# A change to a kernel

A Trainium2 kernel in raw Bass. Each change is traced through the code before it is run; then its result is given, and at the end why.

## The inputs

From the reference program:

~~~python
D_MODEL = 1024
BATCH = 1
SEQ = 256
DEPTH = 2
HEAD_DIM = 64
GROUP_W = D_MODEL // 4
MIX_W = 4 * GROUP_W
DIFF_HEADS = GROUP_W // HEAD_DIM
DIFF_QK_DIM = HEAD_DIM // 2
CONV_W = GROUP_W
CONV_KERNEL = 31
GMLP_HEADS = GROUP_W // HEAD_DIM
GMLP_W = GROUP_W
CHUNK = 128
FOX_HEADS = GROUP_W // HEAD_DIM
FOX_W = GROUP_W
D_FF = ((8 * D_MODEL // 3 + 127) // 128) * 128
Q_BLOCK = 128
N_MOD = 9
EPS = 1e-6
NEG_INF = -1e30
DIFF_Q0 = 0
DIFF_K0 = DIFF_Q0 + DIFF_HEADS * 2 * DIFF_QK_DIM
DIFF_V0 = DIFF_K0 + DIFF_HEADS * 2 * DIFF_QK_DIM
CONV0 = DIFF_V0 + DIFF_HEADS * HEAD_DIM
GMLP0 = CONV0 + 2 * CONV_W
FOX_Q0 = GMLP0 + 2 * GMLP_W
FOX_K0 = FOX_Q0 + FOX_W
FOX_V0 = FOX_K0 + FOX_W
FOX_F0 = FOX_V0 + FOX_W
IN_COLS = FOX_F0 + FOX_HEADS
DIL_GROUPS = ((128, 1), (512, 4), (2048, 16))
HEADS_PER_DIL_GROUP = 4
N_HEADS_A = HEADS_PER_DIL_GROUP * len(DIL_GROUPS)
N_HEADS_B = 6
N_HEADS_C = 6
N_HEADS = N_HEADS_A + N_HEADS_B + N_HEADS_C
MIX_WIDTH = N_HEADS * HEAD_DIM
def setup_inputs(seed=0):
    out = dict(first_inputs(seed))
    for name, value in second_inputs(seed + 1).items():
        if name != "x":
            out[name + "_2"] = value
    return out
def setup_inputs(seed=0):
    import zlib
    import numpy as np
    out = dict(_drawn_inputs(seed))
    spreads = {}
    factors = {'diff_qk_g': 7.763,
     'diff_out_g': 5.028,
     'conv_b': 7.022,
     'conv_norm_g': 5.49,
     'conv_norm_b': 8.0,
     'gmlp_norm_g': 8.0,
     'gmlp_norm_b': 8.0,
     'gmlp_bs': 3.074,
     'fox_qk_g': 8.0}
    for name, (base, spread) in spreads.items():
        noise = np.random.default_rng([zlib.crc32(name.encode()), seed]).standard_normal(out[name].shape)
        drawn = base * np.exp(spread * noise) if base else spread * noise
        out[name] = jnp.asarray(drawn.astype(out[name].dtype))
    for name, factor in factors.items():
        out[name] = (out[name] * factor).astype(out[name].dtype)
    return out
~~~

## The kernel

This version passes the check below. Parts that the changes do not touch are left out, as marked.

~~~python
from contextlib import ExitStack
import math
import numpy as np
import concourse.bass as bass
from concourse import mybir
F32 = mybir.dt.float32
F32R = mybir.dt.float32r
ALU = mybir.AluOpType
ACT = mybir.ActivationFunctionType
AX = mybir.AxisListType
P = 128
D = 1024
S = 256
L = 2
KT = D // P
# ... lines 16 to 20 left out
MOD_TILES = 9 * KT
# ... lines 22 to 24 left out
RING = 4
# ... lines 26 to 28 left out
R_ADA_B, R_NORM_G, R_CONV_B, R_CONV_G, R_CONV_NB = 0, 72, 96, 98, 100
# ... lines 30 to 33 left out
O_BS = O_WST + 512
O_GG = O_BS + 256
# ... lines 36 to 40 left out
    at, parts = {}, []
    def put(name, a):
        at[name] = sum(p.shape[1] for p in parts)
# ... lines 44 to 55 left out
    cos, sin = np.ones((P, S)), np.zeros((P, S))
    for base in (0, 64):
        for half in (0, 8):
# ... lines 59 to 71 left out
    before = (k < q).astype(np.float32)
    before = np.concatenate([before[:P, :], before[P:, P:]], axis=1)
# ... lines 74 to 93 left out
        self.part, self.layer, self.count = "pre", None, {}
    def layers(self, block):
        for layer in range(L):
# ... lines 97 to 99 left out
        self.layer = None
# ... lines 101 to 103 left out
        self.part, self.count = part, {}
# ... lines 105 to 107 left out
    def step(self, mark=None, sem=None, by=1):
        s = sem or self.own
        self.count[s.name] = self.count.get(s.name, 0) + by
        if mark:
            self.plan.marks[self.part, mark] = (s.name, self.part, self.count[s.name])
        return by
# ... lines 114 to 119 left out
    def at(self, mark=None):
        if mark is None:
            return self._value(self.own.name, self.part, self.count.get(self.own.name, 0))
        if not self.old.marks:
            return 1
        for part in PARTS[PARTS.index(self.part)::-1]:
            if (part, mark) in self.old.marks:
                return self._value(*self.old.marks[part, mark])
        raise KeyError(mark)
    def _chunks(self, phase, n, one, two):
        layer = self.layer or 0
# ... lines 131 to 133 left out
    def freed(self, phase, i, before=False):
        return self._chunks(phase, (START[phase] + i) // RING + (1 if before else 2),
                            CHUNKS["one"] // RING, CHUNKS["two"] // RING)
    def arrived(self, phase, i):
        n = START[phase] + i
        y = 2 if phase in TWO else 0
        loads = n // RING + 1 + (y if phase in TWO and n >= START["y"] else 0)
        return 16 * self._chunks(phase, loads, CHUNKS["one"] // RING, CHUNKS["two"] // RING + y)
# ... lines 142 to 151 left out
FF_PARTS = ((0, 6), (6, 6), (12, 5), (17, 5))
DN_PARTS = ((0, 8), (8, 8), (16, 8), (24, 8))
assert sum(n for _, n in FF_PARTS) == FT
# ... lines 155 to 177 left out
Z_UNITS = (("ca", (0, 1), 768, False), ("cg", (2, 3), 1024, False), ("dq", (4,), 0, False), ("dk", (5,), 256, False),
# ... lines 179 to 182 left out
ROTARY = Z2_ORDER[:10]
BEFORE_HEADS = 13
Z2_UNITS = tuple((i, (2 * p, 2 * p + 1) if p < 2 else (p + 2,), 256 * i, 12 <= i < 18) for p, i in enumerate(Z2_ORDER))
# ... lines 186 to 188 left out
Z2_BETWEEN = between_heads()
AFTER_F2, AFTER_DN = ("f1", "z2 0"), ("z2 1", "final")
def slot_of(phase, i):
    return (START[phase] + i) % RING
# ... lines 193 to 209 left out
        self.name, self.kind, self.maps, self.out_tile, self.half = name, kind, maps, out_tile, half
# ... lines 211 to 213 left out
HEADS_TWO = [Head(f"a{j}", "soft", [(4 * g + j, (4 * g + j) // 2, (4 * g + j) // 2, f"window{g}") for g in range(3)],
                  j // 2, j % 2) for j in range(4)]
# ... lines 216 to 224 left out
def place_heads(heads):
    n = {"two banks": 0, "four banks": 0, "stick banks": 0, "tp": 0, "pb": 0, "ps": 0}
    banks = {"two banks": (2, 3), "four banks": (2, 3, 0, 1), "stick banks": (2, 3, 4, 5), "pb": (4, 5)}
    last = {}
    def take(kind, size, frees):
# ... lines 230 to 233 left out
        before = last.get((kind, i))
        last[kind, i] = frees
# ... lines 236 to 256 left out
def build(nc, dram, out, at, old):
    plan = Plan()
    with ExitStack() as ctx:
# ... lines 260 to 263 left out
        bank = ctx.enter_context(nc.psum_tensor("bank", [P, 8, 512], F32))
# ... lines 265 to 268 left out
        hn, hn_lo = sb("hn", KT, S, dtype=F32R), sb("hn_lo", KT, S, dtype=F32R)
        square, square_sum = sb("square", 2, S), sb("square_sum", S)
        rstd = sb("rstd", S)
# ... lines 272 to 276 left out
        norm2 = sb("norm2", 40)
        stat = sb("stat", 4, 16)
        small = sb("small", 64)
# ... lines 280 to 286 left out
        def view(start, *dims):
            n = int(np.prod(dims))
            assert start + n <= ARENA
            v = arena[:, start:start + n]
            names = " ".join(f"d{i}" for i in range(len(dims)))
            if len(dims) == 1:
                return v
            return v.rearrange(f"p ({names}) -> p {names}", **{f"d{i}": d for i, d in enumerate(dims[1:], 1)})
# ... lines 295 to 326 left out
        q2 = view(0, 24, S)
        k2 = view(6144, 12, S)
        v2 = view(9216, 2, MIXW2)
        gates = view(12288, 24, S)
        o2_hi, o2_lo = rounded("o2_hi", 18432, KT, S), rounded("o2_lo", 0, KT, S)
        merged_parts = rounded("merged_parts", 2048, 2, KT, S)
# ... lines 333 to 338 stand in the diff
        ident, ones = tab("ident"), tab("ones")
# ... lines 340 to 345 stand in the diff
        silu_done, relu_done = sem("silu_done"), sem("relu_done")
        parts_done = sem("parts_done")
        weights_rounded, weights_split = sem("weights_rounded"), sem("weights_split")
        weights_free = [sem(f"weights_free_{i}") for i in range(RING)]
        weights_in = [sem(f"weights_in_{i}") for i in range(RING)]
# ... lines 351 to 367 left out
        def _(sp):
# ... lines 369 to 387 left out
            for l in range(L):
                for r, name in ((R_ADA_B, "ada_b"), (R_CONV_B, "conv_b"), (R_CONV_G, "conv_norm_g"),
                                (R_CONV_NB, "conv_norm_b")):
                    src = dram[name][l].rearrange("(k p) -> k p", p=P)
# ... lines 392 to 517 left out
        def _(pe):
# ... lines 519 to 619 left out
            def merged_product(i):
                q, outs = split_slot("wo", i), [bank[:, 2 * (i % 2) + c, 0:S] for c in range(2)]
                for half in range(2):
# ... lines 623 to 635 left out
                    last.then_inc(weights_used, eng.step(f"used wo {i}" if half else f"half used wo {i}", weights_used))
            def norm_sum(n):
                pe.wait_ge(vector_done, eng.at(f"added {n} 5"))
                mm(norm_total, ones, square_sum[:], start=True, stop=False)
                for k in (6, 7):
# ... lines 641 to 646 stand in the diff
                for j in range(4):
                    js = slice(j * P, (j + 1) * P)
                    last = mm(bank[:, 7, col + j:col + j + 1], ada_acc[:, n % 2, js], ones[:, 0:1], start=True, stop=True)
# ... lines 650 to 669 left out
            def ada_turn(c):
                pe.wait_ge(scalar_done, eng.at(f"ada row {c}"))
                col = ada_column(c)
# ... lines 673 to 690 left out
            def ffn(s, layer, following):
                for p in range(PAIRS):
                    for r in range(2):
                        b = bank[:, 2 * (p % 2) + r].rearrange("p (c s) -> p c s", c=2)
                        free = ((silu_done, f"{s} hi {p - 2}") if r else (parts_done, f"{s} gated {p - 2}"),)
                        product(s + "in", (2 * p + r,), (b[:, 0], b[:, 1]), first=s if p == r == 0 else None,
                                free=free if p >= 2 else ())
# ... lines 698 to 709 left out
            def scores(hd, q, k, maps=(0, 1)):
                for m, (qi, ki, _, _) in enumerate(hd.maps):
                    if m not in maps:
                        continue
                    sbk, free = hd.sb[m]
# ... lines 715 to 727 left out
            def turned(hd, q, k, tile):
# ... lines 729 to 737 left out
                for m in range(len(hd.pb)):
                    pb, free = hd.pb[m]
# ... lines 740 to 744 left out
            def outputs(heads, i, v, tt):
# ... lines 746 to 750 left out
                for m in range(n):
                    for hd in pair:
                        pe.wait_ge(scalar_done, eng.at(f"copied {hd.name} {m}"))
                    for late in range(2):
                        for hd in pair:
                            rows = slice(64 * hd.half, 64 * hd.half + 64)
                            col = hd.maps[m][2] * P + 64 * hd.half
# ... lines 758 to 762 left out
            def attention(heads, q_of, tile, tt, filler, scored=0):
                for i in range(len(heads) + STEPS_AFTER):
                    if scored <= i < len(heads):
                        scores(heads[i], *q_of(heads[i])[:2])
                    filler(i, 0)
                    if i < len(heads) and len(heads[i].maps) == 3:
                        scores(heads[i], *q_of(heads[i])[:2], maps=(2,))
                    filler(i, 1)
                    due = [j for j, hd in enumerate(heads) if j + lag(heads, j) + 1 == i and hd.half]
                    for j in due:
                        if len(heads[j].ps) == 3:
                            outputs(heads, j, q_of(heads[j])[2], tt)
                    for j, hd in enumerate(heads):
                        if j + lag(heads, j) == i:
                            turned(hd, *q_of(hd)[:2], tile)
                    for j in due:
                        if len(heads[j].ps) < 3:
                            outputs(heads, j, q_of(heads[j])[2], tt)
            for layer in eng.layers("one"):
# ... lines 782 to 791 left out
                def z_unit(i):
                    name, chunks, _, tm = Z_UNITS[i]
                    b = bank[:, i % 4].rearrange("p (c s) -> p c s", c=2)
                    product("z", chunks, (b[:, 0], b[:, 1]), token_major=tm,
                            first="z" if i == 0 else None,
                            free=(z_free[name],) if name in z_free else ())
# ... lines 798 to 831 left out
                def between(i, rest):
# ... lines 833 to 847 left out
                    if i == 10:
                        pe.wait_ge(scalar_done, eng.at("od rstd"))
                        mixed_product(0, MIX_EARLY, {4: "mix parts 4", 2: "mix parts 2"})
                attention(HEADS_ONE, lambda hd: (qd, kd, vd) if hd.kind == "diff" else (qf, kf, vf),
                          tile1, turned1, between, scored=1)
                mixed_product(0, (0, 1, 6, 7), {0: "mix parts 0", 6: "heads d0 2", 7: "heads d0 3"})
                for i in range(1, 4):
                    mixed_product(i)
# ... lines 856 to 874 stand in the diff
                def filler(i, rest):
                    for p, half in Z2_BETWEEN[i][1:] if rest else Z2_BETWEEN[i][:1]:
                        z2_unit(p, (half,))
                    if not rest:
# ... lines 879 to 885 stand in the diff
                    q = split_slot("y", i)
                    half_ready("y", i, 0)
                    if i >= 2:
# ... lines 889 to 896 stand in the diff
                            ws = slice(c * P, (c + 1) * P)
                            for k in range(k0, k0 + nk):
                                if c == 0 and k == 4:
                                    half_ready("y", i, 1)
                                last = terms(b[:, c], w_hi[:, q, k, ws], w_lo[:, q, k, ws], o2_hi[:, k], o2_lo[:, k],
                                             False, k == k0, k == k0 + nk - 1)
                                if c == 1 and k == 3:
                                    last.then_inc(weights_used, eng.step(f"half used y {i}", weights_used))
                        if br == 1:
                            last.then_inc(tensor_done, eng.step(f"y {i}"))
                    last.then_inc(weights_used, eng.step(f"used y {i}", weights_used))
                for i in range(4):
                    merged_product(i)
                for i in range(16):
                    b = bank[:, i % 4].rearrange("p (c s) -> p c s", c=2)
                    product("up", (i,), (b[:, 0], b[:, 1]), first=None if i else "up",
                            free=((parts_done, f"up split {i - 4}"),) if i >= 4
# ... lines 914 to 945 left out
        def _(act):
# ... lines 947 to 964 left out
            def round_half(phase, i, half):
                r, q = slot_of(phase, i), split_slot(phase, i)
                k0, n = halves(phase, i)[half]
                act.wait_ge(weights_used, eng.split_chunk(phase, i) * 2 + half + 1)
                f(w_hi[:, q, half * 4:half * 4 + n], ring[:, r, k0:k0 + n], ACT.Copy).then_inc(weights_rounded, 1)
            def round_chunk(phase, i):
                act.wait_ge(weights_in[slot_of(phase, i)], eng.arrived(phase, i))
                for half in range(2):
                    round_half(phase, i, half)
            def round_to(phase, n):
                for i in range(ahead[0], n + 1):
                    round_chunk(phase, i)
                ahead[0] = max(ahead[0], n + 1)
# ... lines 978 to 980 left out
            def take_squares(n, ks):
                for k in ks:
                    act.wait_ge(vector_done, eng.at(f"h {n} {k}"))
                    if k >= 3:
                        act.wait_ge(vector_done, eng.at(f"added {n} {k - 2}"))
                    f(square[:, k % 2] if k else norm_rstd, h[:, k], ACT.Square) \
                        .then_inc(scalar_done, eng.step(f"square {n} {k}"))
            def norm_root(n, dst=norm_rstd, scale=-0.5):
                act.wait_ge(tensor_done, eng.at(f"sum {n}"))
# ... lines 990 to 1003 stand in the diff
                for k in range(KT):
                    act.wait_ge(vector_done, eng.at(f"normed k {n} {k}"))
                    if shift is None:
                        i = f(hn[:, k, :], normed[:, k % 2], ACT.Copy)
                    else:
                        i = f(hn[:, k, :], normed[:, k % 2], ACT.Identity, bias=mod[:, shift + k:shift + k + 1])
                    i.then_inc(scalar_done, eng.step(f"hi {n} {k}"))
                    for at_k, half in late:
                        if k == at_k:
                            if half == 0:
                                act.wait_ge(weights_in[slot_of(phase, 1)], eng.arrived(phase, 1))
                            round_half(phase, 1, half)
            def squares_and_norm(n, phase, shift=None):
                round_chunk(phase, 0)
                act.wait_ge(weights_in[slot_of(phase, 1)], eng.arrived(phase, 1))
                round_half(phase, 1, 0)
                take_squares(n, (6, 7))
                if phase[0] == "z":
                    round_half(phase, 1, 1)
                    norm(n, phase, shift)
                else:
                    norm(n, phase, shift, late=((4, 1),))
            def ffn(s, following):
                functions("silu_and_others")
                for p in range(PAIRS):
# ... lines 1029 to 1033 left out
                    for i in (2 * p + 2, 2 * p + 3):
                        if i < 2 * PAIRS:
                            round_chunk(s + "in", i)
                        else:
                            round_chunk(s + "out", i - 2 * PAIRS)
                    act.wait_ge(vector_done, eng.at(f"{s} mult {p}"))
                    f(gated[:, 2 * p:2 * p + 2, 0, :], bank[:, 2 * j].rearrange("p (c s) -> p c s", c=2), ACT.Copy) \
                        .then_inc(silu_done, eng.step(f"{s} hi {p}", silu_done))
                functions(ln_exp)
                for i in range(2, 16):
# ... lines 1044 to 1049 stand in the diff
                f(qs[:, j], bank[:, b], ACT.Square).then_inc(scalar_done, eng.step(f"{name} squares"))
            def group_rstd(name, b, j, width, after=None):
                act.wait_ge(tensor_done, eng.at(f"{name} sum"))
                if after:
                    act.wait_ge(vector_done, eng.at(after))
                f(rr[:, j], bank[:, b], ACT.Ln, bias=eps, scale=1.0 / width).then_inc(scalar_done, eng.step())
                act.wait_ge(scalar_done, eng.at())
                f(rr[:, j], rr[:, j], ACT.Exp, scale=-0.5).then_inc(scalar_done, eng.step(f"{name} rstd"))
            def exps(hd, tile):
# ... lines 1059 to 1071 left out
                scale = 32 ** -0.5 if hd.kind == "diff" else 1.0
# ... lines 1073 to 1094 left out
            def attention(heads, tile, tt, between, after):
                for i in range(len(heads) + STEPS_AFTER):
                    if i < len(heads):
                        exps(heads[i], tile)
                    between(i)
                    for j, hd in enumerate(heads):
                        if j + lag(heads, j) == i:
                            copies(hd, tile, tt)
                    after(i)
# ... lines 1104 to 1111 left out
            for layer in eng.layers("one"):
# ... lines 1113 to 1168 left out
                def between(i):
# ... lines 1170 to 1187 left out
                    if i == 8:
# ... lines 1189 to 1191 left out
                        for j in range(2):
                            f(mix[:, 2 + j, :], cd[:, j, :], ACT.Silu,
                              bias=par[:, R_CONV_NB + j:R_CONV_NB + j + 1],
                              scale=par[:, R_CONV_G + j:R_CONV_G + j + 1]) \
# ... lines 1196 to 1207 left out
                take_squares("f2", (2, 3))
                round_chunk("f2in", 0)
                take_squares("f2", (4, 5))
                act.wait_ge(weights_in[slot_of("f2in", 1)], eng.arrived("f2in", 1))
                round_half("f2in", 1, 0)
                take_squares("f2", (6, 7))
# ... lines 1214 to 1238 stand in the diff
                        copy_out(p)
                round_to("z2", BEFORE_HEADS + 3)
                def between(i):
                    for p, half in Z2_BETWEEN[i + 1] if i + 1 < len(Z2_BETWEEN) else ():
                        if half == 0:
                            round_to("z2", p + 2)
                def after(i):
# ... lines 1246 to 1250 left out
                    if i == len(Z2_BETWEEN) - 3:
                        round_chunk("y", 0)
                    if i == len(Z2_BETWEEN) - 2:
                        gate(0)
# ... lines 1255 to 1262 stand in the diff
                attention(HEADS_TWO, tile2, turned2, between, after)
                def merged_hi(i):
                    act.wait_ge(vector_done, eng.at(f"merged {i}"))
                    f(merged_parts[:, 0, 2 * i:2 * i + 2],
                      bank[:, 3 * (i % 2)].rearrange("p (c s) -> p c s", c=2), ACT.Copy) \
                        .then_inc(scalar_done, eng.step(f"merged hi {i}"))
# ... lines 1269 to 1272 left out
                act.wait_ge(weights_in[slot_of("y", 3)], eng.arrived("y", 3))
# ... lines 1274 to 1280 left out
                round_chunk("wo", 1)
                merged_hi(3)
                for i in range(4):
                    if i < 2:
                        round_chunk("wo", i + 2)
                    if i == 2:
# ... lines 1287 to 1293 stand in the diff
                norm_root("up", rstd[:], -1.0)
                for i in range(16):
                    act.wait_ge(weights_used, eng.at(f"used up {i}"))
                    if i >= 2:
                        act.wait_ge(vector_done, eng.at(f"up squared {i - 2}"))
                    f(act_tmp[:, i % 2], bank[:, i % 4], ACT.Relu).then_inc(relu_done, eng.step(f"up relu {i}", relu_done))
                    if i < 14:
                        round_chunk("up", i + 2)
                    else:
                        round_chunk("dn", i - 14)
                    act.wait_ge(vector_done, eng.at(f"up squared {i}"))
                    f(up2[:, 2 * i:2 * i + 2, 0, :], bank[:, i % 4].rearrange("p (c s) -> p c s", c=2), ACT.Copy) \
                        .then_inc(relu_done, eng.step(f"up hi {i}", relu_done))
                for i in range(2, 16):
# ... lines 1308 to 1313 stand in the diff
            f(roots, bank[:, 4, 0:2], ACT.Ln, bias=eps, scale=1.0 / D).then_inc(scalar_done, eng.step())
            act.wait_ge(scalar_done, eng.at())
            f(roots, roots, ACT.Exp, scale=-0.5).then_inc(scalar_done, eng.step())
# ... lines 1317 to 1326 left out
        def _(dve):
            eng = Engine(dve, vector_done, plan, old)
            tt, ts, stt = dve.tensor_tensor, dve.tensor_scalar, dve.scalar_tensor_tensor
            def col(t, i):
                return t[:, i:i + 1]
# ... lines 1332 to 1339 left out
            def ada_sum(layer, c):
# ... lines 1341 to 1344 left out
                part, turned_ = bank[:, 5 + c % 2], bank[:, 6 - c % 2]
# ... lines 1346 to 1368 left out
            def modulation(layer, first, last):
                if layer == first == 0:
                    dve.wait_ge(ada_reduced, 2)
                    dve.wait_ge(tensor_done, eng.at("first ada 3"))
                    sums = bank[:, 7, MOD_TILES:MOD_TILES + last]
                else:
                    place = 4 * ada_place(first // 4)
                    sums = ada_folded[:, place:place + last - first]
# ... lines 1377 to 1405 left out
            def scale_norm(n, gains, shift=None):
                dve.wait_ge(vector_done, eng.at())
                dve.wait_ge(scalar_done, eng.at(f"rstd {n}"))
                for k in range(KT + 1):
                    if k < KT:
                        if k >= 2:
                            dve.wait_ge(vector_done, eng.at())
                        stt(normed[:, k % 2], h[:, k, :], gains(k), norm_rstd,
                            ALU.mult, ALU.mult) \
                            .then_inc(vector_done, eng.step(f"normed k {n} {k}"))
                    if k:
                        dve.wait_ge(scalar_done, eng.at(f"hi {n} {k - 1}"))
                        if shift is None:
                            i = tt(hn_lo[:, k - 1, :], normed[:, (k - 1) % 2], hn[:, k - 1, :], ALU.subtract)
                        else:
                            i = stt(hn_lo[:, k - 1, :], normed[:, (k - 1) % 2], col(mod, shift + k - 1),
                                    hn[:, k - 1, :], ALU.add, ALU.subtract)
                        i.then_inc(vector_done, eng.step(f"split {n} {k - 1}"))
# ... lines 1424 to 1429 stand in the diff
                    if (s, p) == ("f2", 9):
                        ada_fold(layer, 2)
# ... lines 1432 to 1439 left out
                    dve.wait_ge(weights_used, eng.at(f"used {s}in {2 * p + 1}"))
# ... lines 1441 to 1451 left out
                for g in range(4):
# ... lines 1453 to 1455 left out
                    if g:
                        add_squares(following, g - 1)
                    for c in range(2):
                        k = 2 * g + c
                        if c == 0:
                            dve.wait_ge(tensor_done, eng.at(f"{s} out {g}"))
                        else:
# ... lines 1463 to 1468 stand in the diff
                    t, sp_ = tile[:, hd.tp[0][0]], tile[:, hd.tp[1][0]]
                    if hd.tp[1][1]:
                        dve.wait_ge(tensor_done, eng.at(hd.tp[1][1]))
                    dve.wait_ge(scalar_done, eng.at(f"ln {hd.name}"))
                    stt(sp_, bank[:, hd.sb[0][0], 0:SCW], 0.0, t, ALU.max, ALU.add) \
# ... lines 1474 to 1525 left out
            def pair_out(heads, i, dst):
# ... lines 1527 to 1530 left out
                b, mark = bank[:, 6 + hd.pair % 2, 0:S], f"heads {heads[0].name} {hd.pair}"
# ... lines 1532 to 1537 left out
            def conv_taps(n):
                for j in range(tap[0], min(tap[0] + n, CONV_K)):
                    if j:
                        dve.wait_ge(vector_done, eng.at())
                    for i in range(2):
                        w = col(par, O_CW + 2 * j + i)
                        src = yp[:, i, j:j + S]
                        part = bank[:, 7, i * S:(i + 1) * S]
# ... lines 1546 to 1551 left out
            def attention(heads, tile, dst, filler, scored=0):
                for i in range(len(heads) + STEPS_AFTER):
                    three = i < len(heads) and len(heads[i].maps) == 3
                    if scored <= i < len(heads):
                        maxima(heads[i], tile, (0, 1) if three else (0, 1, 2))
                    for j, hd in enumerate(heads):
                        if j + 1 == i:
                            scaling(hd, tile)
                    if three:
                        maxima(heads[i], tile, (2,))
                    for j in range(len(heads)):
                        if j + lag(heads, j) + 1 == i:
                            pair_out(heads, j, dst)
                    filler(i)
            for layer in eng.layers("one"):
# ... lines 1567 to 1656 left out
                gain, shift = par[:, O_GG:O_GG + 256], par[:, O_GG + 256:O_GG + 512]
# ... lines 1658 to 1668 left out
                bias = par[:, O_BS:O_BS + 256].rearrange("p (i o t) -> p i o t", i=2, o=1)
# ... lines 1670 to 1703 left out
                for i in range(4):
                    if i:
                        add_squares("f2", i - 1)
                    for c in range(2):
# ... lines 1708 to 1710 left out
                        else:
                            dve.wait_ge(weights_used, eng.at(f"used o {i}"))
# ... lines 1713 to 1715 left out
                scale_norm("f2", lambda k: col(der, 16 + k), 48)
                ffn("f2", 64, layer, AFTER_F2[layer])
            for layer in eng.layers("two"):
                if layer == 0:
# ... lines 1720 to 1728 stand in the diff
                    rot = bank[:, 5 + n % 2].rearrange("p (c s) -> p c s", c=2)
                    half = i % 6 == 4
# ... lines 1731 to 1733 left out
                    tt(by_cos[:, 0:t], src[:, 0:t], cosb[:, 0:t], ALU.mult) \
                        .then_inc(vector_done, eng.step(None if half else f"by cos {i}"))
                    dve.wait_ge(vector_done, eng.at())
                    tt(rot[:, 0:t], rot[:, 0:t], sinb[:, 0:t], ALU.mult).then_inc(vector_done, eng.step())
                    dve.wait_ge(vector_done, eng.at())
                    if i < 6:
# ... lines 1740 to 1746 stand in the diff
                            ts(dst[:, 0:t, m], rot[:, 0:t], tab("in64_eighth", 1, m), None, ALU.mult) \
                                .then_inc(vector_done, eng.step(f"rotated {i}" if m else None))
# ... lines 1749 to 1760 stand in the diff
                    merged = bank[:, 3 * (i % 2)].rearrange("p (c s) -> p c s", c=2)
                    t = act_tmp[:, 0].rearrange("p (c s) -> p c s", c=2)
                    for br in range(3):
                        if br == 2:
                            dve.wait_ge(weights_used, eng.at(f"used y {i}"))
                        b = bank[:, 3 * (i % 2) + br].rearrange("p (c s) -> p c s", c=2)
                        g = gates[:, 8 * br + 2 * i:8 * br + 2 * i + 2, :]
                        tt(t if br else merged, b, g, ALU.mult).then_inc(vector_done, eng.step())
# ... lines 1769 to 1773 left out
                    dve.wait_ge(scalar_done, eng.at(f"merged hi {i}"))
                    tt(merged_parts[:, 1, 2 * i:2 * i + 2], merged, merged_parts[:, 0, 2 * i:2 * i + 2], ALU.subtract) \
                        .then_inc(vector_done, eng.step(f"merged parts {i}"))
                for i in range(4):
                    if i:
                        add_squares("up", i - 1)
                    for c in range(2):
                        k = 2 * i + c
                        if c == 0:
                            dve.wait_ge(tensor_done, eng.at(f"wo {i}"))
                        else:
# ... lines 1785 to 1801 stand in the diff
                    dve.wait_ge(relu_done, eng.at(f"up hi {i}"))
                    two = slice(2 * i, 2 * i + 2)
                    tt(up2[:, two, 1, :], bank[:, i % 4].rearrange("p (c s) -> p c s", c=2), up2[:, two, 0, :],
                       ALU.subtract).then_inc(parts_done, eng.step(f"up split {i}", parts_done))
                for g in range(4):
                    if g:
                        add_squares(AFTER_DN[layer], g - 1)
                    for c in range(2):
                        k = 2 * g + c
                        if c == 0:
                            dve.wait_ge(tensor_done, eng.at(f"dn out {g}"))
                        else:
# ... lines 1814 to 1819 stand in the diff
                                .then_inc(vector_done, eng.step(f"weighted {k}"))
            eng._close()
    return plan
def kernel(**inputs):
    import concourse.bacc as bacc
    from concourse.bass_utils import run_bass_kernel_spmd
    table, at = constant_tables()
    arrays = {name: np.ascontiguousarray(inputs[name]) for name in IN_NAMES}
    arrays["constants"] = table
    def program(old):
        nc = bacc.Bacc("TRN2", target_bir_lowering=False, num_devices=1)
        dram = {n: nc.dram_tensor(f"in_{n}", a.shape, mybir.dt.from_np(a.dtype), kind="ExternalInput").ap()
# ... lines 1832 to 1834 left out
    _, counted = program(Plan())
    nc, _ = program(counted)
    r = run_bass_kernel_spmd(nc, [{f"in_{n}": a for n, a in arrays.items()}], core_ids=[0])
    return r.results[0]["out_0"]
~~~

## The check

Each version is built for the chip and then run in the instruction-level simulator with its race detector on. The run must end, and the outputs must be finite and agree with the reference within bounds. A version can fail by a data race, a semaphore race, a deadlock, NaN or inf, wrong values, a read of memory that it has not written, or a refusal by the build. The simulator fills memory that was never written with NaN and refuses most reads of bytes that still belong to an earlier tile.

## Change 1, to the kernel above

~~~diff
--- before.py
+++ after.py
@@ -333,6 +333,7 @@
         up2 = rounded("up2", 0, 32, 2, S)
         tile2, turned2 = view(20480, SLOTS, SCW), view(20480 + SLOTS * SCW, SLOTS, SCW)
         by_cos = view(20480, 2, S)
+        cos_by_rstd, sin_by_rstd = view(20992, S), view(21248, S)
         result, result_rows = view(16384, KT, S), view(0, 2, D)
         def tab(name, n=P, off=0):
             return const[:, at[name] + off:at[name] + off + n]
@@ -340,6 +341,8 @@
         norm_total, norm_rstd = bank[:, 4, 0:S], bank[:, 4, S:2 * S]
         normed = bank[:, 5:7, 0:S]
         eps = tab("eps", 1)
+        token_total, token_rstd = bank[:, 7, 0:2], small[:, 52:54]
+        by_token = rstd.rearrange("p (o s) -> p o s", o=1).to_broadcast([P, 2, S])
         tensor_done, scalar_done = sem("tensor_done"), sem("scalar_done")
         vector_done, pool_done = sem("vector_done"), sem("pool_done")
         weights_used = sem("weights_used")
@@ -641,6 +644,13 @@
                     pe.wait_ge(scalar_done, eng.at(f"square {n} {k}"))
                     last = mm(norm_total, ones, square[:, k % 2], start=False, stop=(k == 7))
                 last.then_inc(tensor_done, eng.step(f"sum {n}"))
+            def norm_tokens(n):
+                sums = (square_sum, square[:, 0], square[:, 1])
+                for i, squares in enumerate(sums):
+                    for t in range(2):
+                        last = mm(token_total[:, t:t + 1], squares[:, t * P:(t + 1) * P], ones[:, 0:1],
+                                  start=i == t == 0, stop=i == 2 and t == 1, skip_group_check=True)
+                last.then_inc(tensor_done, eng.step(f"tokens {n}"))
             def ada_reduce(layer, c):
                 n, col = ada_sums(layer, c), ada_column(c)
                 pe.wait_ge(ada_summed, n + 1)
@@ -856,19 +866,24 @@
                 norm_sum("f2")
                 ffn("f2", layer, AFTER_F2[layer])
             for layer in eng.layers("two"):
-                norm_sum(f"z2 {layer}")
+                def copied_by(i):
+                    return (scalar_done if 12 <= i < 18 else vector_done, f"z2 out {i}")
                 def freed_by(p):
                     i = Z2_UNITS[p][0]
-                    return (vector_done, f"by cos {i}") if i in ROTARY else (scalar_done, f"z2 out {i}")
+                    return (vector_done, f"by cos {i}") if i in ROTARY else copied_by(i)
                 def z2_unit(p, part=(0, 1)):
                     _, chunks, _, tm = Z2_UNITS[p]
                     b = (bank[:, p % 4] if p < BEFORE_HEADS else bank[:, p % 2]).rearrange("p (c s) -> p c s", c=2)
                     before = p - (4 if p <= BEFORE_HEADS else 2)
                     product("z2", chunks, (b[:, 0], b[:, 1]), token_major=tm, part=part,
-                            free=(freed_by(before),) if before >= 0 and 0 in part else (),
+                            free=(freed_by(before),) if before >= 0 and 0 in part
+                            else ((vector_done, f"h z2 {layer} {4 if layer else 6}"),) if p == 0 else (),
                             first=f"z2 {layer}" if p == 0 else None)
                 for p in range(BEFORE_HEADS):
                     z2_unit(p)
+                    if p == 0:
+                        norm_sum(f"z2 {layer}")
+                        norm_tokens(f"z2 {layer}")
                 pe.wait_ge(vector_done, eng.at(f"rotated {ROTARY[-1]}"))
                 pe.wait_ge(scalar_done, eng.at("z2 out 14"))
                 pe.wait_ge(vector_done, eng.at("unseen in parts"))
@@ -879,7 +894,8 @@
                         return
                     for unit, step in ((15, 5), (16, 9), (5, 11), (11, 11), (17, 13)):
                         if step == i:
-                            pe.wait_ge(scalar_done, eng.at(f"z2 out {unit}"))
+                            by, mark = copied_by(unit)
+                            pe.wait_ge(by, eng.at(mark))
                 attention(HEADS_TWO, lambda hd: (q2, k2, v2), tile2, turned2, filler)
                 y_parts = (("a", 0, 2), ("b", 2, 3), ("c", 5, 3))
                 for i in range(4):
@@ -889,8 +905,8 @@
                         pe.wait_ge(vector_done, eng.at(f"merged parts {i - 2}"))
                     for br, (_, k0, nk) in enumerate(y_parts):
                         if i == 0:
-                            if br == 1:
-                                pe.wait_ge(scalar_done, eng.at("z2 out 29"))
+                            if br < 2:
+                                pe.wait_ge(vector_done, eng.at(f"z2 out {28 + br}"))
                             pe.wait_ge(vector_done, eng.at(f"heads a0 {(1, 4, 7)[br]}"))
                         b = bank[:, 3 * (i % 2) + br].rearrange("p (c s) -> p c s", c=2)
                         for c in range(2):
@@ -990,14 +1006,14 @@
                 f(rstd[:], norm_total, ACT.Ln, bias=eps, scale=1.0 / D).then_inc(scalar_done, eng.step())
                 act.wait_ge(scalar_done, eng.at())
                 f(dst, rstd[:], ACT.Exp, scale=scale).then_inc(scalar_done, eng.step(f"rstd {n}"))
-            def weigh_up(ks, gain_at):
+            def weigh(n, ks, gain_at):
                 for k in ks:
-                    act.wait_ge(vector_done, eng.at(f"h up {k}"))
+                    act.wait_ge(vector_done, eng.at(f"h {n} {k}"))
                     if k >= 2:
-                        act.wait_ge(vector_done, eng.at(f"split up {k - 2}"))
+                        act.wait_ge(vector_done, eng.at(f"split {n} {k - 2}"))
                     gain = norm2[:, gain_at + k:gain_at + k + 1]
                     f(normed[:, k % 2], h[:, k], ACT.Identity, scale=gain).then_inc(scalar_done, eng.step())
-                    f(hn[:, k, :], h[:, k], ACT.Identity, scale=gain).then_inc(scalar_done, eng.step(f"hi up {k}"))
+                    f(hn[:, k, :], h[:, k], ACT.Identity, scale=gain).then_inc(scalar_done, eng.step(f"hi {n} {k}"))
             def norm(n, phase, shift=None, begun=False, late=()):
                 if not begun:
                     norm_root(n)
@@ -1044,6 +1060,8 @@
                     round_chunk(s + "out", i)
                     if i in (5, 9, 13):
                         take_squares(following, (i // 2 - 2, i // 2 - 1))
+                        if following == "z2 0":
+                            weigh(following, (i // 2 - 2, i // 2 - 1), 0)
             def squares(name, b, j, i):
                 round_to("z", i + 1)
                 act.wait_ge(weights_used, eng.at(f"used z {i}"))
@@ -1214,25 +1232,30 @@
                 norm("f2", "f2in", 48, late=((4, 1),))
                 ffn("f2", AFTER_F2[layer])
             for layer in eng.layers("two"):
-                squares_and_norm(f"z2 {layer}", "z2")
+                round_chunk("z2", 0)
+                act.wait_ge(weights_in[slot_of("z2", 1)], eng.arrived("z2", 1))
+                round_half("z2", 1, 0)
+                weigh(f"z2 {layer}", (6, 7), 8 * layer)
+                take_squares(f"z2 {layer}", (6, 7))
+                round_half("z2", 1, 1)
                 ahead[0] = 2
+                round_to("z2", 3)
+                norm_root(f"z2 {layer}")
+                f(rstd[:], rstd[:], ACT.Exp, scale=-0.5).then_inc(scalar_done, eng.step(f"rstd by token {layer}"))
+                act.wait_ge(tensor_done, eng.at(f"tokens z2 {layer}"))
+                f(token_rstd, token_total, ACT.Ln, bias=eps, scale=1.0 / D).then_inc(scalar_done, eng.step())
+                act.wait_ge(scalar_done, eng.at())
+                f(token_rstd, token_rstd, ACT.Exp, scale=-0.5).then_inc(scalar_done, eng.step())
+                act.wait_ge(scalar_done, eng.at())
                 def copy_out(p):
                     i, chunks, _, _ = Z2_UNITS[p]
+                    if not 12 <= i < 18:
+                        return
                     act.wait_ge(weights_used, eng.at(f"used z2 {chunks[-1]}"))
                     b = bank[:, p % 4] if p < BEFORE_HEADS else bank[:, p % 2]
-                    b = b.rearrange("p (t s) -> p t s", t=2)
-                    if i == 5:
-                        for a in range(2):
-                            f(q2[:, 4 * i:4 * i + 4, :].rearrange("p (t a) s -> p t a s", a=2)[:, :, a], b, ACT.Identity,
-                              scale=tab("in64_eighth", 1, a)).then_inc(scalar_done, eng.step(f"z2 out {i}" if a else None))
-                        return
-                    if i == 11:
-                        dst = k2[:, 10:12, :]
-                    elif i < 18:
-                        dst = v2[:, :, 256 * (i - 12):256 * (i - 11)]
-                    else:
-                        dst = gates[:, 2 * (i - 18):2 * (i - 17), :]
-                    f(dst, b, ACT.Copy).then_inc(scalar_done, eng.step(f"z2 out {i}"))
+                    for t in range(2):
+                        f(v2[:, t, 256 * (i - 12):256 * (i - 11)], b[:, t * S:(t + 1) * S], ACT.Identity,
+                          scale=token_rstd[:, t:t + 1]).then_inc(scalar_done, eng.step(f"z2 out {i}" if t else None))
                 for p in range(BEFORE_HEADS):
                     round_to("z2", Z2_UNITS[p][1][-1] + 1)
                     if Z2_UNITS[p][0] not in ROTARY:
@@ -1255,8 +1278,7 @@
                     if i == len(Z2_BETWEEN) - 1:
                         round_chunk("y", 1)
                 def gate(i):
-                    if i == 2:
-                        act.wait_ge(scalar_done, eng.at("z2 out 29"))
+                    act.wait_ge(vector_done, eng.at(f"z2 out {26 + i}"))
                     for br in range(3):
                         g = gates[:, 8 * br + 2 * i:8 * br + 2 * i + 2, :]
                         f(g, g, ACT.Sigmoid).then_inc(scalar_done, eng.step(f"gate {i}" if br == 2 else None))
@@ -1287,7 +1309,7 @@
                         round_chunk("up", 0)
                     if i < 3:
                         take_squares("up", (2 * i, 2 * i + 1))
-                    weigh_up((2 * i, 2 * i + 1), 16 + 8 * layer)
+                    weigh("up", (2 * i, 2 * i + 1), 16 + 8 * layer)
                     if i == 3:
                         round_chunk("up", 1)
                 take_squares("up", (6, 7))
@@ -1308,6 +1330,8 @@
                     round_chunk("dn", i)
                     if i in (5, 9, 13):
                         take_squares(AFTER_DN[layer], (i // 2 - 2, i // 2 - 1))
+                        if AFTER_DN[layer] == "z2 1":
+                            weigh("z2 1", (i // 2 - 2, i // 2 - 1), 8)
             take_squares("final", (6, 7))
             roots = small[:, 48:50]
             act.wait_ge(tensor_done, eng.at("sum final"))
@@ -1424,6 +1448,11 @@
             def gated_scale(dst, scale_at, gain_at, layer):
                 return stt(der[:, dst:dst + 8], mod[:, scale_at:scale_at + 8], 1.0,
                            par_all[:, layer, gain_at:gain_at + 8], ALU.add, ALU.mult)
+            def weighed(n, g):
+                for k in (2 * g, 2 * g + 1):
+                    dve.wait_ge(scalar_done, eng.at(f"hi {n} {k}"))
+                    tt(hn_lo[:, k, :], normed[:, k % 2], hn[:, k, :], ALU.subtract) \
+                        .then_inc(vector_done, eng.step(f"split {n} {k}"))
             def ffn(s, gate_at, layer, following):
                 for p in range(PAIRS):
                     j = p % 2
@@ -1463,6 +1492,8 @@
                             dve.wait_ge(weights_used, eng.at(f"used {s}out {4 * g + 3}"))
                         stt(h[:, k], bank[:, out_bank(g, c), 0:S], col(der, 24 + k), h[:, k], ALU.mult, ALU.add) \
                             .then_inc(vector_done, eng.step(f"h {following} {k}"))
+                    if following == "z2 0" and g < 3:
+                        weighed(following, g)
             def maxima(hd, tile, maps=(0, 1, 2)):
                 st = stat[:, hd.u % 4]
                 if hd.kind == "stick":
@@ -1720,9 +1751,14 @@
                     for dst, src in ((ident_r, "ident"), (unseen, "before_neg")):
                         dve.tensor_copy(dst[:], tab(src)).then_inc(vector_done, eng.step("unseen in parts"))
                 dve.wait_ge(vector_done, eng.at())
-                scale_norm(f"z2 {layer}", lambda k: col(norm2, 8 * layer + k))
-                cosb = tab("cos", S).rearrange("p (o s) -> p o s", o=1).to_broadcast([P, 2, S])
-                sinb = tab("sin", S).rearrange("p (o s) -> p o s", o=1).to_broadcast([P, 2, S])
+                weighed(f"z2 {layer}", 3)
+                dve.wait_ge(scalar_done, eng.at(f"rstd z2 {layer}"))
+                for dst, src in ((cos_by_rstd, "cos"), (sin_by_rstd, "sin")):
+                    tt(dst, tab(src, S), norm_rstd, ALU.mult).then_inc(vector_done, eng.step())
+                dve.wait_ge(vector_done, eng.at())
+                dve.wait_ge(scalar_done, eng.at(f"rstd by token {layer}"))
+                cosb = cos_by_rstd.rearrange("p (o s) -> p o s", o=1).to_broadcast([P, 2, S])
+                sinb = sin_by_rstd.rearrange("p (o s) -> p o s", o=1).to_broadcast([P, 2, S])
                 for n, i in enumerate(ROTARY):
                     dve.wait_ge(weights_used, eng.at(f"used z2 {Z2_UNITS[n][1][-1]}"))
                     src = bank[:, n % 4].rearrange("p (c s) -> p c s", c=2)
@@ -1740,7 +1776,7 @@
                         dst = q2[:, 4 * i:4 * i + 4, :].rearrange("p (t a) s -> p t a s", a=2)
                         tt(rot[:, 0:t], rot[:, 0:t], by_cos[:, 0:t], ALU.add).then_inc(vector_done, eng.step())
                         for m in range(2 if half else 0):
-                            ts(dst[:, 1, m], src[:, 1], tab("in64_eighth", 1, m), None, ALU.mult) \
+                            stt(dst[:, 1, m], src[:, 1], tab("in64_eighth", 1, m), rstd[:], ALU.mult, ALU.mult) \
                                 .then_inc(vector_done, eng.step(f"by cos {i}" if m else None))
                         dve.wait_ge(vector_done, eng.at())
                         for m in range(2):
@@ -1749,12 +1785,26 @@
                     else:
                         k0 = 2 * (i - 6)
                         if half:
-                            dve.tensor_copy(k2[:, k0 + 1, :], src[:, 1]).then_inc(vector_done, eng.step(f"by cos {i}"))
+                            tt(k2[:, k0 + 1, :], src[:, 1], rstd[:], ALU.mult).then_inc(vector_done, eng.step(f"by cos {i}"))
                         tt(k2[:, k0:k0 + t, :], rot[:, 0:t], by_cos[:, 0:t], ALU.add) \
                             .then_inc(vector_done, eng.step(f"rotated {i}"))
                     dve.wait_ge(vector_done, eng.at())
-                attention(HEADS_TWO, tile2, lambda hd: (o2_hi[:, hd.out_tile, :], o2_lo[:, hd.out_tile, :]),
-                          lambda i: None)
+                def scaled_out(step):
+                    for p, half in Z2_BETWEEN[step]:
+                        i, chunks, _, _ = Z2_UNITS[p]
+                        if half == 0 or 12 <= i < 18:
+                            continue
+                        dve.wait_ge(weights_used, eng.at(f"used z2 {chunks[-1]}"))
+                        b = bank[:, p % 2].rearrange("p (t s) -> p t s", t=2)
+                        if i == 5:
+                            for a in range(2):
+                                stt(q2[:, 4 * i:4 * i + 4, :].rearrange("p (t a) s -> p t a s", a=2)[:, :, a], b,
+                                    tab("in64_eighth", 1, a), by_token, ALU.mult, ALU.mult) \
+                                    .then_inc(vector_done, eng.step(f"z2 out {i}" if a else None))
+                            continue
+                        dst = k2[:, 10:12, :] if i == 11 else gates[:, 2 * (i - 18):2 * (i - 17), :]
+                        tt(dst, b, by_token, ALU.mult).then_inc(vector_done, eng.step(f"z2 out {i}"))
+                attention(HEADS_TWO, tile2, lambda hd: (o2_hi[:, hd.out_tile, :], o2_lo[:, hd.out_tile, :]), scaled_out)
                 for i in range(4):
                     dve.wait_ge(tensor_done, eng.at(f"y {i}"))
                     dve.wait_ge(scalar_done, eng.at(f"gate {i}"))
@@ -1785,17 +1835,13 @@
                             dve.wait_ge(weights_used, eng.at(f"used wo {i}"))
                         tt(h[:, k, :], bank[:, 2 * (i % 2) + c, 0:S], h[:, k, :], ALU.add) \
                             .then_inc(vector_done, eng.step(f"h up {k}"))
-                    for k in (2 * i, 2 * i + 1):
-                        dve.wait_ge(scalar_done, eng.at(f"hi up {k}"))
-                        tt(hn_lo[:, k, :], normed[:, k % 2], hn[:, k, :], ALU.subtract) \
-                            .then_inc(vector_done, eng.step(f"split up {k}"))
-                rstd_2 = rstd.rearrange("p (o s) -> p o s", o=1).to_broadcast([P, 2, S])
+                    weighed("up", i)
                 for i in range(16):
                     dve.wait_ge(relu_done, eng.at(f"up relu {i}"))
                     if i == 0:
                         dve.wait_ge(scalar_done, eng.at("rstd up"))
                     both = bank[:, i % 4].rearrange("p (c s) -> p c s", c=2)
-                    tt(both, both, rstd_2, ALU.mult).then_inc(vector_done, eng.step())
+                    tt(both, both, by_token, ALU.mult).then_inc(vector_done, eng.step())
                     dve.wait_ge(vector_done, eng.at())
                     tt(bank[:, i % 4], act_tmp[:, i % 2], bank[:, i % 4], ALU.mult) \
                         .then_inc(vector_done, eng.step(f"up squared {i}"))
@@ -1814,6 +1860,8 @@
                             dve.wait_ge(weights_used, eng.at(f"used dn {4 * g + 3}"))
                         tt(h[:, k], bank[:, 2 * (g % 2) + c, 0:S], h[:, k], ALU.add) \
                             .then_inc(vector_done, eng.step(f"h {AFTER_DN[layer]} {k}"))
+                        if c and layer == 0 and g < 3:
+                            weighed("z2 1", g)
                         if layer + 1 == L:
                             dve.wait_ge(vector_done, eng.at())
                             ts(result[:, k], h[:, k], col(norm2, 32 + k), None, ALU.mult) \
~~~

### Trace

1. The hunks in order:
- Views: `cos_by_rstd` 20992..21248 and `sin_by_rstd` 21248..21504 in the arena, after `by_cos`.
- `token_total` is bank 7 columns 0:2. `token_rstd` is `small[:, 52:54]`. `by_token` broadcasts `rstd`.
- PE gains `norm_tokens`: six fp32 matmuls into bank 7, mark `tokens`.
- PE part two: unit 0 goes before `norm_sum`. It waits on `h z2 0 6` or `h z2 1 4`. Free marks move to `vector_done` for all units except 12..17.
- PE filler and the y product wait on the new marks.
- ACT: `weigh_up` becomes `weigh(n, ks, gain_at)`, called inside the out/dn loops.
- ACT part two: late weigh, squares, roots by row and by token. `copy_out` keeps only the V units. `gate` waits on `z2 out {26 + i}`.
- DVE: `weighed` runs after groups 0..2 and at the head of part two. Cos and sin are scaled, halves use `rstd`, and `scaled_out` is the attention filler. The up loop is refactored.

2. Algebra. `hn` now holds h·gain, so each z2 product lacks rstd of its token. Feature-major banks have tokens on the free axis, so `tt(dst, b, by_token, ALU.mult)` is right. Rotary: src·cos·rstd plus rot·sin·rstd is right, as rotation is linear. The half units get `rstd[:]`. V is token-major: bank columns t*256..t*256+255 hold token block t, scaled by `token_rstd[:, t:t + 1]`. This closes.

3. `norm_tokens`: `start=i == t == 0` is true only for i=0, t=0. The Trainium skill's PSUM page says that start clears the bank's bits. So column 1's first matmul, without start, overwrites, and later ones add to both columns. Stationary squares [128,128] times `ones[:, 0:1]` gives 128 token sums. The three sources hold k 0..5, 6 and 7, as in `norm_sum`, whose waits on `added 5` and `square 6`, `7` come first on PE. Bank 7 is otherwise printed for conv, ada and head outputs, all earlier work whose results reached h.

4. Can unit 0 overwrite bank 0 too early? In dn, bank is `2 * (g % 2) + c`: bank 0 serves k=0 and k=4, so `h z2 1 4` frees it. For the FFN, pair 10 is on banks 0 and 1. The body of `out_bank` is left out; a wait on k=6 fits group 3, c=0 on bank 0. Unit 1 (bank 1) follows `norm_sum`, which waits for square 7, itself after h 7. The other banks close there.

5. Deadlock between ACT and DVE in dn, layer 0. DVE g=0: h 0, h 1, then `weighed` waits hi 0 and hi 1. ACT at i=5 first rounds chunk 5, needing PE to have used chunk 3, in group 0. It then squares 0,1 and weighs 0,1. No wait on DVE beyond h 1.
i=9: square 3 waits `added 1`, made at DVE g=1 before h 2. Weigh 2 waits split 0, done at g=0. DVE g=1 then waits hi 3.
i=13: square 5 waits `added 3`, made at g=2. Weigh 4,5 wait splits 2,3.
PE group 2 needs banks of group 0, freed before `weighed` 0. Group 3 needs those of group 1, freed before `weighed` 1. There is no cycle.

6. Head of part two. ACT: weigh 6,7 wait splits 4,5 (g=2). Squares 6,7 wait added 4,5 (g=3). `round_to("z2", 3)` rounds chunks 2,3 and needs PE to have used chunks 0 and 1. Unit 0 is those two chunks and needs both halves of chunk 1 (`round_half(..., 1, 1)` precedes), hi 7 and split 7. DVE gives split 7 by `weighed(..., 3)` before waiting for the rstd. It runs on.

7. Banks 5 and 6 (`normed`) during out/dn: the products use banks 0..3. ACT writes bank 5+k%2 after `split k-2`, and DVE reads after `hi k`, which follows the normed write. No two engines meet there. `hn` writes during dn follow `up relu 15`, after `used up 15`, so up's reads of hn are over. In the FFN, the last `mult` waits for the last in chunk.

8. Rstd chain on ACT. `norm_root` writes rstd by Ln, waits, then Exp reads rstd into `norm_rstd`. Next comes `f(rstd[:], rstd[:], ACT.Exp, scale=-0.5)`. Its input was waited for. Its write comes after the previous instruction's read with no wait: is that a race? The Trainium skill's PSUM page calls ScalarE's queue strict FIFO. The VectorE page's named same-engine hazard is a read after a write. For a write after a read it says nothing. `scale_norm` does wait in such a place for k >= 2. The second instruction streams the same elements in the same order behind the first, so no changed value reaches the first on a FIFO engine. Some doubt about the detector stays.

9. `token_rstd`: Ln after `tokens`, wait, Exp, wait, then V copies: covered. Whether `small` 52:54 has another user is left out; printed roots use 48:50. DVE reads `norm_rstd` after `rstd z2`, and `rstd` after `rstd by token`. `cos_by_rstd` is completed by `dve.wait_ge(vector_done, eng.at())` before use. Its bytes overlap tile2, whose use starts after the rotary loop's last wait.

10. `scaled_out`. Operands: one PSUM tensor, one broadcast SBUF tensor, a [P,1] constant; legal for VectorE. PE waits in step s for outputs of unit p-2. Where a pair is due in step s, DVE reaches its filler only after `pair_out`, which needs PE's `outputs` after `filler(i, 1)`. So in such a step a need on a unit finished in the same step would lock. That takes four halves in one step, or a deadline unit finishing in its own deadline step. There are 17 units (34 halves) over 16 heads plus the tail, about two per step. The body of `between_heads` is left out. Nothing printed shows the cycle.

11. Gates: gate i reads rows of units 18+i, 22+i and 26+i, and waits for the last. `gate(0)` ran at step len-2 after ACT's own copies. DVE's filler for that step needs only ACT copies made before `after`, so it can finish. The y product's br 0 and br 1 wait units 28 and 29 on banks 0 and 1, the last users there.

12. V units: 12..14 precede the heads, as `z2 out 14` implies; 15, 16 and 17 are copied by ACT and `copied_by` names `scalar_done` for them. Units 5 and 11 are on DVE, and the filler selects `vector_done`. `rstd` is not rewritten until `norm_root("up")`, after the merged values that depend on every gate.

13. Weighing: no certain fault. The riskiest new accesses are the filler's scaling under PE's waits and the in-place rstd Exp; the first is closed by completion one step ahead as far as printed, the second only against the Ln, by the `eng.at()` wait inside `norm_root`. The forecast is that the version passes, with residual risk of a deadlock in the unseen schedule or a detector complaint on rstd.

Verdict before the run: it passes the check (chance of passing: 70 in 100).

### Result

The version passed the check. It also gave the right result on a Trainium2 chip.

## Why change 1 passed

A near version failed with a data race:

~~~text
PsumBankConflict: PSUM bank conflict (core 0): PE WRITE(bank) and the earlier DVE READ(bank) both use PSUM bank 0, partitions 0-31, and nothing orders them: the earlier instruction is DVE instruction #1342 and engine PE is only synchronized with DVE instructions through #1339.
Prior Instruction I-24678 : DVE TensorTensor wait:S[weights_used]>=434 out=[dt.float32@arena_set+17408:[[25088, 128], [1, 512]]] in=[dt.float32@bank_set:[[4096, 128], [1, 512]], dt.float32@rstd_set:[[256, 128], [0, 2], [1, 256]]] op=AluOpType.mult  update:S[vector_done]++1
[cut]
~~~

From that version to this one:

~~~diff
--- before.py
+++ after.py
@@ -906,6 +906,6 @@
                     for br, (_, k0, nk) in enumerate(y_parts):
                         if i == 0:
-                            if br == 1:
-                                pe.wait_ge(vector_done, eng.at("z2 out 29"))
+                            if br < 2:
+                                pe.wait_ge(vector_done, eng.at(f"z2 out {28 + br}"))
                             pe.wait_ge(vector_done, eng.at(f"heads a0 {(1, 4, 7)[br]}"))
                         b = bank[:, 3 * (i % 2) + br].rearrange("p (c s) -> p c s", c=2)
~~~

The weak place is the handover of bank 0 from z2 gate unit 28 to the y product. For `i == 0`, `br == 0` PE writes `bank[:, 3 * (i % 2) + br]`, bank 0. Gate unit 28 is read from a bank by DVE in `tt(dst, b, by_token, ALU.mult)`. The line `if br < 2:` with `f"z2 out {28 + br}"` makes PE wait for units 28 and 29 before writing banks 0 and 1.

The near version had `if br == 1`, so only unit 29 was named. Its message fits unit 28: the output starts at arena 17408, which is 12288 + 20 * 256, so `gates` row 20, and 2 * (28 - 18) = 20; the input is bank 0 and `rstd`. PE was ordered only through DVE #1339, short of read #1342. The wait on `heads a0 1` did not cover it.

In the old passing kernel ACT made this copy; likely ACT's queue order and the later rounding that PE awaits for y covered it, but `half_ready` is not printed. The rule comes from the message and from the PSUM page: two engines on one bank and quadrant must be ordered. The near version on a chip: not run.

The trace in hindsight. The forecast was right. Step 11 decided it: "The y product's br 0 and br 1 wait units 28 and 29 on banks 0 and 1", and of these two waits the near version lacked the one for unit 28. Step 13 ranked the filler's scaling and the in-place Exp as riskier and did not name this handover.

Step 10's doubt about a cycle through `between_heads` rested on a left-out body, as did step 4's `out_bank` and step 9's question of other users of `small`. The pass settles that no deadlock arises and that the detector accepts the second Exp on `rstd` after `norm_root`.

To carry over. When PSUM evacuation moves from ScalarE to VectorE, list the last reader of every bank that the next PE phase writes, and check that PE waits for each one's new mark, or for a mark that follows it, before its first write there.
